# A change to a kernel

A Trainium2 kernel in Tile. Each change is traced through the code before it is run; then its result is given, and at the end why.

## The inputs

From the reference program:

~~~python
D_MODEL = 1024
BATCH = 1
SEQ = 1024
DEPTH = 1
HEAD_DIM = 64
N_Q_HEADS = 8
N_KV_HEADS = 2
Q_REP = N_Q_HEADS // N_KV_HEADS
ATTN_WIDTH = N_Q_HEADS * HEAD_DIM
KV_WIDTH = N_KV_HEADS * HEAD_DIM
WINDOW = 128
ATTN_BLOCK = 128
N_GMLP_GROUPS = 8
GMLP_WIDTH = D_MODEL - ATTN_WIDTH
GMLP_GROUP_DIM = GMLP_WIDTH // N_GMLP_GROUPS
CHUNK = 128
MIX_WIDTH = ATTN_WIDTH + GMLP_WIDTH
IN_WIDTH = ATTN_WIDTH + 2 * KV_WIDTH + 2 * GMLP_WIDTH
N_EXPERTS = 32
TOP_K = 4
D_FF = D_MODEL
SWIGLU_LIMIT = 7.0
SWIGLU_ALPHA = 1.702
MOE_BLOCK = 128
LN_EPS = 1e-5
DEEPNORM_ALPHA = (2.0 * DEPTH) ** 0.25
DEEPNORM_BETA = (8.0 * DEPTH) ** -0.25
NEG_INF = -1e30
kernel_name = "hybrid_swa_sink_gmlp_moe_deepnorm"
~~~

The reference program's inputs, by name, type and shape:

~~~text
x: float32 [1, 1024, 1024]
w_in: float32 [1, 1024, 1792]
b_in: float32 [1, 1792]
sinks: float32 [1, 8]
ln_v_g: float32 [1, 512]
ln_v_b: float32 [1, 512]
w_spatial: float32 [1, 8, 128, 128]
b_spatial: float32 [1, 8, 128]
w_out: float32 [1, 1024, 1024]
b_out: float32 [1, 1024]
ln1_g: float32 [1, 1024]
ln1_b: float32 [1, 1024]
w_router: float32 [1, 1024, 32]
b_router: float32 [1, 32]
w_gate: float32 [1, 32, 1024, 1024]
b_gate: float32 [1, 32, 1024]
w_up: float32 [1, 32, 1024, 1024]
b_up: float32 [1, 32, 1024]
w_down: float32 [1, 32, 1024, 1024]
b_down: float32 [1, 32, 1024]
ln2_g: float32 [1, 1024]
ln2_b: float32 [1, 1024]
~~~

## The kernel

This version passes the check below. Parts that the changes do not touch are left out, as marked.

~~~python
import math
from contextlib import ExitStack
import concourse.bass as bass
import concourse.tile as tile
from concourse import mybir
from concourse._compat import with_exitstack
F32 = mybir.dt.float32
F32R = mybir.dt.float32r
F16 = mybir.dt.float16
I32 = mybir.dt.int32
AF = mybir.ActivationFunctionType
OP = mybir.AluOpType
AX = mybir.AxisListType
PSUM = bass.MemoryType.PSUM
DRAM = bass.MemoryType.DRAM
S, D, NB = 1024, 1024, 8
# ... lines 17 to 21 left out
NE = 32
# ... lines 23 to 25 left out
CAP = [256, 244, 216, 204, 192, 186, 180, 172, 164, 160, 154, 150, 148, 144, 140, 136,
# ... lines 27 to 30 left out
EX = ["onehot", "gather"]
SEQ = {"g": ["g1", "combine", "xcopy", "h0", "g2", "h1", "l0", "l1"] + EX,
       "u": ["u1", "combine", "xcopy", "h0", "h1", "u3", "l0", "u4", "l1", "u5"] + EX,
       "d": ["d1", "combine", "xcopy", "h0", "h1", "l0", "l1"] + EX,
       "last": ["u1", "u3", "u4", "u5", "combine", "xcopy", "h0", "l0", "h1", "l1"] + EX,
# ... lines 36 to 45 stand in the diff
    return (m + 15) // 16 * 16
class Layer:
    def __init__(self, tc, ctx, a):
        self.tc, self.nc, self.a = tc, tc.nc, a
        self.base = ctx.enter_context(tc.tile_pool(name="base", bufs=1))
        self.dram = ctx.enter_context(tc.tile_pool(name="dram", bufs=1, space=DRAM))
    def consts(self):
        nc, p, a = self.nc, self.base, self.a
        self.iden = p.tile([128, 128], F32, name="iden")
# ... lines 55 to 57 left out
        nc.gpsimd.affine_select(self.iden, ones, pattern=[[-1, 128]], compare_op=OP.is_equal, fill=0.0,
                                base=0, channel_multiplier=1)
        self.i4 = p.tile([128, 32], F32, name="i4")
        nc.gpsimd.tensor_copy(self.i4, self.iden[:, 0:32])
        for g in range(1, 4):
            nc.gpsimd.tensor_add(self.i4, self.i4, self.iden[:, 32 * g:32 * g + 32])
        self.mhalf = p.tile([128, 8], F32, name="mhalf")
        nc.gpsimd.memset(self.mhalf, -0.5)
        self.iden16 = p.tile([128, 128], F16, name="iden16")
        nc.gpsimd.tensor_copy(self.iden16, self.iden)
        self.ones16 = p.tile([128, 128], F16, name="ones16")
        nc.gpsimd.memset(self.ones16, 1.0)
        self.below = p.tile([128, 128], F16, name="below")
        nc.gpsimd.affine_select(self.below, self.ones16, pattern=[[1, 128]], compare_op=OP.is_gt, fill=0.0,
                                base=0, channel_multiplier=-1)
        self.iota1 = p.tile([128, 256], F16, name="iota1")
        nc.gpsimd.iota(self.iota1, pattern=[[1, 256]], base=1, channel_multiplier=0,
                       allow_small_or_imprecise_dtypes=True)
        self.dummy = p.tile([128, 2], F32, name="dummy")
        nc.gpsimd.iota(self.dummy[:, 0:1], pattern=[[1, 1]], base=S, channel_multiplier=1,
                       allow_small_or_imprecise_dtypes=True)
        nc.gpsimd.tensor_scalar(self.dummy[:, 1:2], self.dummy[:, 0:1], -1.0, None, op0=OP.mult)
# ... lines 80 to 82 left out
        for g in range(3):
            gs = slice(32 * g, 32 * g + 32)
            nc.gpsimd.affine_select(self.tri[gs], ones[gs, 0:32], pattern=[[-1, 32]], compare_op=OP.is_gt,
# ... lines 86 to 91 left out
        self.ecol = p.tile([32, 1], F16, name="ecol")
        nc.gpsimd.iota(self.ecol, pattern=[[1, 1]], base=0, channel_multiplier=1,
# ... lines 94 to 98 left out
        self.M = p.tile([128, NB, NE], F16, name="M")
        self.cum = p.tile([128, NB + 1, NE], F16, name="cum")
        nc.gpsimd.memset(self.cum[:, 0], 0.0)
        self.TS = p.tile([96, NB, 128], F16, name="TS")
        self.FH = p.tile([128, NB], F32, name="FH")
        self.htab = self.dram.tile([S + 128, 2 * D], F16, name="htab")
        self.h32 = self.dram.tile([S + 128, D], F32, name="h32")
        self.acc = self.dram.tile([S + 128, D], F32, name="acc")
    def row(self, pool, name, n, eng=None):
        t = pool.tile([128, n], F32, name=name)
        (eng or self.nc.gpsimd).dma_start(t, self.a[name].to_broadcast([128, n]))
        return t
    def mixer(self):
# ... lines 112 to 128 left out
        self.pb = self.left.enter_context(tc.tile_pool(name="pb", bufs=1))
# ... lines 130 to 133 left out
    def project(self, raw):
# ... lines 135 to 139 left out
        seq = [(h, pc) for h in range(2) for pc in ORD]
        RW, W, XR, xh, xl = {}, {}, {}, {}, {}
        units = [(i, z) for i, (h, pc) in enumerate(seq) for z in range(1 if pc in TCOL else 2)]
        def load_w(n):
            i, z = units[n]
            pc = seq[i][1]
            t = RW[n] = prw.tile([128, 8, 128] if pc in TCOL else [128, 4, 256], F32, name="rw", bufs=5)
            nc.sync.dma_start(t, a["w_t"][TCOL[pc]] if pc in TCOL else a["w_m"][int(pc[1]), z])
        def split_w(n):
# ... lines 149 to 153 left out
            for k in (slice(0, m), slice(m, 2 * m)):
                nc.scalar.activation(wh[:, k], t[:, k], AF.Copy)
                nc.vector.tensor_sub(wl[:, k], t[:, k], wh[:, k].bitcast(F32))
            W.setdefault(units[n][0], []).append((wh, wl))
# ... lines 158 to 175 left out
        def t_out(i, pt):
# ... lines 177 to 185 left out
            elif pc == "v":
                vt = pl.tile([128, 4, 128], F32, name="vt", bufs=1)
                nc.scalar.activation(vt.rearrange("p a b -> p (a b)"), pt, AF.Identity, bias=self.bT[:, c:c + 1])
                def back():
                    pv = ps.tile([128, 4, 128], F32, name="pst", bufs=2)
# ... lines 191 to 232 left out
        slots = {}
# ... lines 234 to 315 left out
    def stages(self):
# ... lines 317 to 322 left out
        self.bs = p.tile([128, 4, 128], F32, name="bs")
        P, ST, PT, PS = {}, {}, {}, {}
# ... lines 325 to 407 left out
    def start_out(self):
        tc, nc, a = self.tc, self.nc, self.a
        pt = self.pt = self.left.enter_context(tc.tile_pool(name="pt", bufs=1))
        XB = self.XB = {}
# ... lines 412 to 438 left out
    def blocks(self):
        nc, a = self.nc, self.a
        pb, pt, ps = self.pb, self.pt, self.ps
        XB, MX = self.XB, self.MX
# ... lines 443 to 472 left out
        def norm1(b):
# ... lines 474 to 481 left out
            for n in range(2):
                cs = slice(512 * n, 512 * n + 512)
                nc.scalar.activation(x[:, cs], x[:, cs], AF.Identity, scale=mv[:, 2:3], bias=mv[:, 3:4])
        def norm2(b):
# ... lines 486 to 491 left out
            for n in range(2):
                cs = slice(512 * n, 512 * n + 512)
# ... lines 494 to 498 left out
        def norm3a(b):
            hi = HI[b] = pt.tile([128, 2, D], F16, name="t4k", bufs=3)
            nc.scalar.activation(hi[:, 0], XB[b], AF.Copy, scale=HS)
        def norm3b(b, keep=True):
            h, hi = XB[b], HI.pop(b)
            nc.vector.scalar_tensor_tensor(hi[:, 1], h, HS, hi[:, 0], op0=OP.mult, op1=OP.subtract,
                                           accum_out=self.FH[:, b:b + 1])
            nc.sync.dma_start(self.htab[128 * b:128 * b + 128], hi.rearrange("p a d -> p (a d)"))
            if keep:
                keep_h(b)
        def keep_h(b):
            h = XB[b]
            rows = slice(128 * b, 128 * b + 128)
            nc.sync.dma_start(self.h32[rows], h)
            ha = pt.tile([128, D], F32, name="t4k", bufs=3)
            if b < NB - 2:
                nc.gpsimd.tensor_scalar(ha, h, ALPHA, None, op0=OP.mult)
            else:
                nc.scalar.mul(ha, h, ALPHA)
            nc.sync.dma_start(self.acc[rows], ha)
        def route1(b, ns=(0, 1)):
# ... lines 520 to 523 left out
            for n in ns:
                pp = ps.tile([128, 4, 128], F32, name="psc", bufs=2)
                for c in range(4):
                    k = 4 * n + c
                    nc.tensor.transpose(pp[:, c], h[:, 128 * k:128 * k + 128], self.iden)
                nc.scalar.copy(hT[:, 4 * n:4 * n + 4], pp)
        def route2(b):
            hT = H.pop(b)
            pp = PL[b] = ps.tile([128, 512], F32, name="pst", bufs=2)
            for k in range(8):
                gs = slice(32 * (k % 4), 32 * (k % 4) + 32)
                nc.tensor.matmul(pp[gs, :128], wr[:, k], hT[:, k], start=(k < 4), stop=(k >= 4),
# ... lines 536 to 543 left out
        def route3a(b):
# ... lines 545 to 551 left out
            nc.gpsimd.tensor_scalar(gt[:, 32:33], t8[:, 0:1], -1.0, None, op0=OP.mult)
# ... lines 553 to 575 left out
        def route4p(b):
            gt = TK[b][0]
            sk = pb.tile([128, 96], F16, name="sk", bufs=3)
            TK[b] = gt, sk
            nc.vector.scalar_tensor_tensor(sk[:, 0:32], P3.pop(b)[:, :32], 1.0, self.M[:, b], op0=OP.add, op1=OP.mult)
        def route4g(b):
            gt, sk = TK[b]
            TK[b] = sk
            nc.vector.reciprocal(gt[:, 34:35], gt[:, 33:34])
            nc.vector.scalar_tensor_tensor(gt[:, 0:32], gt[:, 0:32], gt[:, 34:35], self.M[:, b], op0=OP.mult, op1=OP.mult)
            nc.vector.tensor_copy(sk[:, 32:64], gt[:, 0:32])
            nc.vector.tensor_sub(gt[:, 0:32], gt[:, 0:32], sk[:, 32:64])
# ... lines 588 to 595 stand in the diff
            nc.vector.tensor_copy(self.TS[:, b], p4[:96, :128])
        s = self
        xb_mul(0)
        xb_add(0)
        def do(f, blk, *x):
# ... lines 601 to 669 left out
        out_mm(b, 1, (4, 5, 6, 7))
        out_add(b, 0)
        self.ahead(0, b - 2)
        out_mm(b, 1, (0, 1, 2, 3))
        route1(b - 1)
# ... lines 675 to 685 stand in the diff
        route1(b, (0,))
        route4p(b - 2)
        early_p(b - 2)
# ... lines 689 to 695 stand in the diff
        route2b(b)
        norm3b(b, False)
        route3a(b)
        route3b(b)
        route4p(b - 1)
        early_p(b - 1)
        route4a(b)
# ... lines 703 to 722 stand in the diff
        self.RW = [p.tile([128, 4, 512], F32, name=f"raw{i}") for i in range(4)]
        self.WT = [p.tile([128, 2, 8, 512], F16, name="wsp0")]
        self.V = p.tile([128, NB, 1 + NE, 2], F16, name="V")
# ... lines 726 to 746 stand in the diff
        self.WT += [p.tile([128, 2, 8, 512], F16, name=f"wsp{i}") for i in range(1, 3)]
        self.XT = [p.tile([128, 2 * D], F16, name=f"xg{i}") for i in range(2)]
        self.nxg = 0
    def choose1(self, b):
        nc = self.nc
# ... lines 752 to 756 left out
    def choose2(self):
        nc, p, pr = self.nc, self.pk, self.pr
        t = self.pb.tile([128, 128], F32, name="lp", bufs=1)
        row, eq, w = t[:96, 0:32], t[:96, 32:64], t[:96, 64:68]
        self.chw = w
        nc.vector.tensor_copy(row, pr[:96, :NE])
# ... lines 763 to 823 stand in the diff
        nc.scalar.copy(t[:m, 2:3], src[:m, 2:3])
        gw = self.GW[j, o] = p.tile([128, 1], F32, name="gw", bufs=16)
        nc.scalar.activation(gw[:m], src[:m, 3:4], AF.Identity, scale=1.0 / G2S, bias=t[:m, 2:3])
    def index(self, j, o, m, src):
        nc, p = self.nc, self.praw
        t = p.tile([128, 4], F32, name="ixf", bufs=4)
        ix = self.IDX[j, o] = p.tile([128, 1], I32, name="ix", bufs=16)
        nc.scalar.activation(t[:m, 0:1], src[:m, 0:1], AF.Identity, bias=self.dummy[:m, 0:1])
        nc.scalar.activation(ix[:m], src[:m, 1:2], AF.Identity, scale=self.dummy[:m, 1:2], bias=t[:m, 0:1])
    def gather(self, j, o, m):
        x = self.XG[j, o] = self.XT[self.nxg % 4]
        self.nxg += 1
        self.nc.gpsimd.indirect_dma_start(out=x[:m], out_offset=None, in_=self.htab,
                                          in_offset=bass.IndirectOffsetOnAxis(ap=self.IDX[j, o][:m], axis=0))
    def hi(self, i, z):
        if z == 0:
            self.W[i] = self.WT[self.nth[i] % 3]
        self.nc.scalar.activation(self.W[i][:, 0, 4 * z:4 * z + 4], self.RAW[i, z], AF.Copy, scale=WS)
    def lo(self, i, z):
        t = self.W[i][:, :, 4 * z:4 * z + 4]
        self.nc.vector.scalar_tensor_tensor(t[:, 1], self.RAW.pop((i, z)), WS, t[:, 0], op0=OP.mult, op1=OP.subtract,
                                            accum_out=self.FL[:, self.nfl:self.nfl + 1])
# ... lines 846 to 863 stand in the diff
            pieces.append(pc or (None, 0, 0))
        self.nth = {}
        for i, pc in enumerate(pieces):
            if pc[0]:
                self.nth[i] = len(self.nth)
        self.E, self.BI, self.RAW = {}, {}, {}
        self.halves = [(i, z) for i, pc in enumerate(pieces) if pc[0] for z in range(2)]
        self.nld, self.summed, self.X = 0, False, []
    def loads(self, most=NFL):
        nc, a, E, BI = self.nc, self.a, self.E, self.BI
        end = len(self.halves)
        while self.summed and end <= self.nld < min(self.nfl + len(self.RW), end + NB // 2):
            v = self.nld - end
            w = self.RW[RING[(self.nld - 4) % 7]].rearrange("p (t a) c -> p t (a c)", t=2)
            nc.sync.dma_start(w, self.acc[256 * v:256 * v + 256].rearrange("(t p) c -> p t c", t=2))
            self.X += [w[:, t] for t in range(2)]
            self.nld += 1
        while self.nld < min(self.nfl + len(self.RW), end, most):
# ... lines 882 to 888 stand in the diff
            w = self.RAW[i, z] = self.RW[self.nld if self.nld < 4 else RING[(self.nld - 4) % 7]]
            nc.sync.dma_start(w, a["w_" + kind][bass.ds(E[j], 1), hf, :, 4 * z:4 * z + 4].rearrange("o p k c -> p (o k) c"))
            self.nld += 1
    def rank(self):
        nc, p, ps = self.nc, self.pm, self.psm
        self.PP = p.tile([128, NB, NE], F16, name="PP")
        w = p.tile([96, 8], F32, name="rkw")
        row = p.tile([128, NE], F32, name="crow")
        tot = p.tile([128, 3, NE], F16, name="tot")
        nc.vector.tensor_copy(tot, self.cum[:, NB:NB + 1].to_broadcast([128, 3, NE]))
        yield
        pr = ps.tile([128, 512], F32, name="pt", bufs=2)
        nc.tensor.matmul(pr[:, :NE], self.ones16, tot[:, 0], start=True, stop=False)
        nc.tensor.matmul(pr[:, :NE], self.ones16[:32], self.bump[:, 0], start=False, stop=True)
        nc.tensor.matmul(pr[:96, 64:65], tot.rearrange("p a e -> p (a e)"), self.ones16[:, 0:1], start=True, stop=False)
        nc.tensor.matmul(pr[:96, 64:65], self.bump.rearrange("p a e -> p (a e)"), self.ones16[:32, 0:1], start=False, stop=True)
# ... lines 905 to 908 left out
        nc.vector.scalar_tensor_tensor(eq, row[:96], w[:, 0:1], self.tri, op0=OP.is_equal, op1=OP.mult)
        nc.vector.scalar_tensor_tensor(eq, row[:96], w[:, 0:1], eq, op0=OP.is_gt, op1=OP.add,
                                       accum_out=w[:, 1:2])
        perm = p.tile([96, 96], F16, name="perm")
        nc.vector.tensor_scalar(perm, self.ibd, w[:, 1:2], None, op0=OP.is_equal)
        cnt = p.tile([32, 1], F16, name="cnt")
        nc.vector.tensor_copy(cnt, pr[:32, 65:66])
        yield
        pe = ps.tile([128, 512], F32, name="pt", bufs=2)
        nc.tensor.matmul(pe[0:1, 0:32], self.ecol, perm[0:32, 0:32], start=True, stop=True)
        nc.tensor.matmul(pe[0:1, 32:64], cnt, perm[0:32, 0:32], start=True, stop=True)
        self.slot_e = p.tile([1, NE], I32, name="slot_e")
        nc.vector.tensor_copy(self.slot_e, pe[0:1, 0:32])
# ... lines 922 to 925 left out
        for g in range(2):
            pv = ps.tile([128, 4, 128], F32, name="pt", bufs=2)
            for i in range(4):
                nc.tensor.matmul(pv[:, i, :96], self.TS[:, 4 * g + i], perm, start=True, stop=True)
            nc.vector.tensor_copy(self.PP[:, 4 * g:4 * g + 4], pv[:, :, 0:32])
            for i in range(2):
                nc.scalar.copy(self.V[:, 4 * g:4 * g + 4, 1:, i], pv[:, :, 32 + 32 * i:64 + 32 * i])
    def moe(self):
        tc, nc, a, pm, ps, pmm = self.tc, self.nc, self.a, self.pw, self.psm, self.pm
        IDX, GW, XG, W = self.IDX, self.GW, self.XG, self.W
        XT, HID, YT = {}, {}, {}
        self.XT += [pm.tile([128, 2 * D], F16, name=f"xg{i}") for i in range(2, 4)]
        def subs(j):
            n = CAP[j]
            return [(0, min(n, 128))] + ([(128, n - 128)] if n > 128 else [])
        def wide(j):
            o, m = subs(j)[-1]
            return o + whole(m)
        def onehot(j):
            n = wide(j)
            oh = OH[j] = pm.tile([128, NB, n], F16, name="oh", bufs=1)
            nc.vector.tensor_tensor(oh, self.iota1[:, None, :n].to_broadcast([128, NB, n]),
                                    self.PP[:, :, j:j + 1].to_broadcast([128, NB, n]), op=OP.is_equal)
        def rows_of(j):
            oh = OH.pop(j)
            pt = ps.tile([128, 512], F32, name="pt", bufs=2)
            for i, (o, m) in enumerate(subs(j)):
                m = whole(m)
                p4 = PT[j, o] = pt[:, 4 * i:4 * i + 4]
                for b in range(NB):
                    nc.tensor.matmul(p4[:m].rearrange("p (a c) -> p a c", c=2), oh[:, b, o:o + m], self.cols(b, j), start=(b == 0), stop=(b == NB - 1))
        def index(j):
            for o, m in subs(j):
                src, m = PT.pop((j, o)), whole(m)
                self.index(j, o, m, src)
                self.weight(j, o, m, src)
        def gather(j):
            for o, m in subs(j):
                self.gather(j, o, whole(m))
        XP = {}
        def xpose(j, o, m):
            if o == 0:
                XT[j] = pm.tile([128, 2, 8, CAP[j]], F16, name=f"xt{j % 2}", bufs=1)
            x = XG.pop((j, o))
            for z in range(2):
                pt = XP[j, o, z] = ps.tile([128, 8, 128], F16, name="pt", bufs=2)
                for k in range(8):
                    nc.tensor.transpose(pt[:, k, :m], x[:m, z * D + 128 * k:z * D + 128 * k + 128],
                                        self.iden16[:m, :m])
# ... lines 975 to 977 left out
        pieces, at, BI, hi, lo = self.pieces, self.at, self.BI, self.hi, self.lo
        OH, PT, PG = {}, {}, {}
# ... lines 980 to 985 left out
        def bc(t, c0, nf, n):
            return t[:, c0:c0 + nf, None].to_broadcast([128, nf, n])
        def groups(j):
            nf = 4 if CAP[j] <= 128 and j < NE - 1 else 2
            return [(f, nf) for f in range(0, 4, nf)]
        def multiply(i):
            kind, j, hf = pieces[i]
            n = CAP[j]
            w = W.pop(i)
            x = (HID if kind == "d" else XT)[j]
            for f, nf in groups(j):
                pt = ps.tile([128, 512], F32, name="p" + kind, bufs=2)
                pt = PG[kind, j, hf, f] = pt[:, :nf * n].rearrange("p (f n) -> p f n", n=n)
                if (kind, j, hf) != ("d", NE - 1, 0):
                    for q in range(nf):
                        mm(pt[:, q], w, x, f + q)
            if (kind, j, hf) == ("d", NE - 1, 0):
                for q in range(2):
                    for ks in ((0, 4), (4, 8)):
                        for f, nf in groups(j):
                            mm(PG[kind, j, hf, f][:, q], w, x, f + q, ks)
        GV, UV = {}, {}
        def evac(k, out, src, bi, c, nf, n):
            if k == "g":
                for q in range(nf):
                    nc.scalar.activation(out[:, q], src[:, q], AF.Identity, scale=1.0 / (HS * WS), bias=bi[:, c + q:c + q + 1])
            else:
                nc.vector.scalar_tensor_tensor(out, src, 1.0 / (HS * WS), bc(bi, c, nf, n), op0=OP.mult, op1=OP.add)
        def tmp(nm, n, nf):
            return pm.tile([128, 512], F32, name=nm, bufs=2)[:, :nf * n].rearrange("p (f n) -> p f n", n=n)
        def gate1(j, hf, f, nf):
            n, c = CAP[j], 4 * hf + f
            gv = GV[j, c] = tmp("gv", n, nf)
            evac("g", gv, PG.pop(("g", j, hf, f)), BI[j], c, nf, n)
# ... lines 1020 to 1022 left out
        def glu1(j, hf, f, nf):
            n, c = CAP[j], 4 * hf + f
            if c == 0:
                HID[j] = pm.tile([128, 2, 8, n], F16, name=f"hid{j % 2}", bufs=2)
            uv = UV[j, c] = tmp("uv", n, nf)
            evac("u", uv, PG.pop(("u", j, hf, f)), BI[j], 8 + c, nf, n)
            nc.vector.tensor_scalar(uv, uv, LIMIT, -LIMIT, op0=OP.min, op1=OP.max)
        def glu3(j, c):
            nc.vector.scalar_tensor_tensor(UV[j, c], UV[j, c], 1.0, GV[j, c], op0=OP.add, op1=OP.mult)
        def glu4(j, c, nf):
            nc.scalar.activation(HID[j][:, 0, c:c + nf], UV[j, c], AF.Copy, scale=ZS)
        def glu5(j, c, nf):
            h = HID[j][:, :, c:c + nf]
            nc.vector.scalar_tensor_tensor(h[:, 1], UV[j, c], ZS, h[:, 0], op0=OP.mult, op1=OP.subtract)
        def down(j, hf, f, nf):
            n = CAP[j]
            c = 4 * hf + f
# ... lines 1040 to 1043 left out
            nc.vector.scalar_tensor_tensor(YT[j][:, c:c + nf, :n], PG.pop(("d", j, hf, f)), 1.0 / (ZS * WS),
                                           bc(BI[j], 16 + c, nf, n), op0=OP.mult, op1=OP.add)
        YP = {}
        def turn(j, o, m):
            m = whole(m)
            for g in range(2):
                pt = YP[j, o, g] = ps.tile([128, 4, 128], F32, name="pt", bufs=2)
                for i in range(4):
                    nc.tensor.transpose(pt[:m, i], YT[j][:, 4 * g + i, o:o + m], self.iden)
        def combine(j, o, m):
            m = whole(m)
# ... lines 1055 to 1058 left out
            nc.gpsimd.indirect_dma_start(out=self.acc, out_offset=bass.IndirectOffsetOnAxis(ap=IDX[j, o][:m], axis=0),
                                         in_=y[:m], in_offset=None, compute_op=OP.add)
        TL = NE - 1
        def last1(j):
            m = whole(CAP[j])
            y = self.yl = pm.tile([128, D], F32, name="y", bufs=2)
            for g in range(2):
                cs = slice(512 * g, 512 * g + 512)
# ... lines 1067 to 1069 left out
        def last2(j):
            m = whole(CAP[j])
            self.sums(self.xl[:m], self.fmv[:m, :, NB], self.junk[:m])
            nc.gpsimd.indirect_dma_start(out=self.acc, out_offset=bass.IndirectOffsetOnAxis(ap=IDX[j, 0][:m], axis=0),
                                         in_=self.yl[:m], in_offset=None, compute_op=OP.add)
        def last3(j):
            m = whole(CAP[j])
            x, mv = self.xl, self.fmv[:, :, NB]
            for g in range(2):
                cs = slice(512 * g, 512 * g + 512)
                nc.vector.scalar_tensor_tensor(x[:m, cs], x[:m, cs], mv[:m, 0:1], self.l2g[:m, cs], op0=OP.add, op1=OP.mult)
                nc.vector.scalar_tensor_tensor(x[:m, cs], x[:m, cs], mv[:m, 2:3], self.l2b[:m, cs], op0=OP.mult, op1=OP.add)
            nc.gpsimd.indirect_dma_start(out=a["out"], out_offset=bass.IndirectOffsetOnAxis(ap=IDX[j, 0][:m], axis=0),
                                         in_=x[:m], in_offset=None)
        n = len(pieces)
        ev = {}
# ... lines 1086 to 1097 stand in the diff
                for f in (turn, combine):
                    ev.setdefault((at["d", j, 1] + 2 + q, f.__name__), []).append((f, (j, o, m)))
        def run(i, *names):
            for nm in names:
                for f, x in ev.pop((i, nm), []):
                    f(*x)
        rank = self.rank()
# ... lines 1105 to 1122 stand in the diff
            def each(k, fn, *x):
                if kind == k:
                    for f, nf in gr:
                        fn(*[{"j": j, "hf": hf, "f": f, "nf": nf, "c": 4 * hf + f}[q] for q in x])
            for st in SEQ["last" if (kind, j, hf) == ("u", NE - 1, 1) else kind]:
                if st == "h0" or st == "h1":
                    for x in sp[int(st[1]):int(st[1]) + 1]:
                        hi(*x)
                elif st == "l0" or st == "l1":
                    for x in sp[int(st[1]):int(st[1]) + 1]:
                        lo(*x)
                elif st == "g1":
                    each("g", gate1, "j", "hf", "f", "nf")
                elif st == "g2":
                    each("g", gate2, "j", "c")
                elif st == "u1":
                    each("u", glu1, "j", "hf", "f", "nf")
# ... lines 1140 to 1145 left out
                elif st == "d1":
                    each("d", down, "j", "hf", "f", "nf")
# ... lines 1148 to 1151 left out
            run(i, "rows_of")
            if i == n - 7:
                self.norm_rows(*(x.bitcast(F32) for x in self.XT[:2]))
                self.fmv = pmm.tile([128, 4, NB + 1], F32, name="fmv")
                self.xl, self.junk = (x.bitcast(F32) for x in self.XT[2:])
            if i == n - 5:
                self.summed = True
# ... lines 1159 to 1165 stand in the diff
                else:
                    self.first_norm(k[0], int(k[1]))
        self.flags(pmm)
        assert not ev
    def sums(self, x, mv, junk):
# ... lines 1171 to 1174 left out
        nc.gpsimd.tensor_scalar(mv[:, 1:2], mv[:, 1:2], 1.0 / D, EPS, op0=OP.mult, op1=OP.add)
        nc.gpsimd.tensor_tensor(mv[:, 2:3], mv[:, 1:2], self.mhalf[:m, 0:1], op=OP.pow)
    def first_norm(self, f, b):
        nc, a = self.nc, self.a
        x, mv = self.X[b], self.fmv[:, :, b]
        if f == "s":
            self.sums(x, mv, self.junk)
        else:
            nc.vector.scalar_tensor_tensor(x, x, mv[:, 0:1], self.l2g, op0=OP.add, op1=OP.mult)
            nc.vector.scalar_tensor_tensor(x, x, mv[:, 2:3], self.l2b, op0=OP.mult, op1=OP.add)
            nc.sync.dma_start(a["out"][128 * b:128 * b + 128], x)
    def flags(self, pm):
        nc = self.nc
        bad = pm.tile([128, NFL + NB], F32, name="bad")
        nc.vector.tensor_scalar(bad[:, :NFL], self.FL, 0.0, 0.0, op0=OP.mult, op1=OP.not_equal)
        nc.vector.tensor_scalar(bad[:, NFL:], self.FH, 0.0, 0.0, op0=OP.mult, op1=OP.not_equal)
        bs = pm.tile([128, 1], F16, name="bads")
        nc.vector.tensor_reduce(bs, bad, axis=AX.X, op=OP.max)
        pt = self.psm.tile([128, 512], F32, name="pt", bufs=2)
        nc.tensor.matmul(pt[:, 0:1], self.ones16, bs, start=True, stop=True)
        self.ok = pm.tile([128, 1], F32, name="okf")
        nc.vector.tensor_scalar(self.ok, pt[:, 0:1], 0.5, None, op0=OP.is_lt)
        self.flag = pm.tile([1, 4], I32, name="flag")
        most = pm.tile([1, 1], F32, name="most")
        nc.vector.tensor_scalar(self.over[:, NE:], self.ok[0:1], -1.0, 1.0, op0=OP.mult, op1=OP.add)
        nc.vector.tensor_reduce(most, self.over, axis=AX.X, op=OP.max)
        nc.vector.tensor_scalar(self.flag[:, 0:1], most, 0.0, None, op0=OP.max)
        nc.vector.tensor_copy(self.flag[:, 1:2], self.over[:, NE:])
    def rescue(self):
        tc, nc, a, pm = self.tc, self.nc, self.a, self.pm
        flag, ok = self.flag, self.ok
        some = nc.values_load(flag[0:1, 0:1], min_val=0, max_val=S)
        with tc.If(some > 0):
            with tc.tile_pool(name="rq", bufs=1) as p, tc.tile_pool(name="psq2", bufs=1, space=PSUM) as ps:
                allr = nc.values_load(flag[0:1, 1:2], min_val=0, max_val=1)
                first = p.tile([128, NE], F32, name="firsts")
                for j in range(NE):
                    nc.vector.memset(first[:, j:j + 1], float(CAP[j]))
                nc.vector.tensor_scalar(first, first, ok, None, op0=OP.mult)
# ... lines 1214 to 1226 left out
                which = p.tile([1, 2], I32, name="which")
                nc.vector.tensor_copy(which[:, 0:1], nb[:, NE - 1:])
                with tc.If(allr > 0):
                    for b in range(NB):
                        x = p.tile([128, D], F32, name="x", bufs=2)
                        nc.sync.dma_start(x, self.h32[128 * b:128 * b + 128])
                        nc.vector.tensor_scalar(x, x, ALPHA, None, op0=OP.mult)
                        nc.sync.dma_start(self.acc[128 * b:128 * b + 128], x)
                nk = nc.values_load(which[0:1, 0:1], min_val=0, max_val=NE * NB)
                with tc.For_i(0, nk, 1):
                    nc.vector.tensor_scalar(step, nb, cur[:, 0:1], None, op0=OP.is_le)
                    nc.vector.tensor_reduce(cur[:, 1:2], step, axis=AX.X, op=OP.add)
                    nc.vector.tensor_copy(which[:, 1:2], cur[:, 1:2])
                    nc.vector.tensor_scalar(cur[:, 0:1], cur[:, 0:1], 1.0, None, op0=OP.add)
# ... lines 1241 to 1245 left out
    def block(self, p, ps, j, past):
        nc, a = self.nc, self.a
        vj = p.tile([128, NB, 4], F16, name="vj")
        nc.vector.tensor_copy(vj[:, :, 0:2], self.V[:, :, 0])
        nc.vector.tensor_copy(vj[:, :, 2:4], self.V[:, :, 1:][:, :, bass.ds(j, 1)].rearrange("p b o c -> p b (o c)"))
        pj = p.tile([128, NB], F32, name="pj")
        nc.vector.tensor_copy(pj, self.PP[:, :, bass.ds(j, 1)].rearrange("p b o -> p (b o)"))
        at = p.tile([128, 1], F32, name="at")
        nc.vector.tensor_copy(at, past)
        e = nc.sync.value_load(self.slot_e[0:1, bass.ds(j, 1)], min_val=0, max_val=NE - 1)
# ... lines 1256 to 1258 left out
        nc.vector.tensor_scalar(io, self.iota1[:, :128], at, None, op0=OP.add)
        nc.vector.tensor_scalar(past, at, 128.0, None, op0=OP.add)
        oh = p.tile([128, NB, 128], F16, name="oh")
        for b in range(NB):
            nc.vector.tensor_scalar(oh[:, b], io, pj[:, b:b + 1], None, op0=OP.is_equal)
        pt = ps.tile([128, 512], F32, name="pa", bufs=1)
# ... lines 1265 to 1268 left out
        ix = p.tile([128, 1], I32, name="ix")
        nc.vector.scalar_tensor_tensor(t[:, 0:1], t[:, 1:2], self.dummy[:, 1:2], t[:, 0:1], op0=OP.mult, op1=OP.add)
        nc.vector.tensor_scalar(ix, t[:, 0:1], self.dummy[:, 0:1], None, op0=OP.add)
        gw = p.tile([128, 1], F32, name="gw")
        nc.vector.scalar_tensor_tensor(gw, t[:, 3:4], 1.0 / G2S, t[:, 2:3], op0=OP.mult, op1=OP.add)
        x = p.tile([128, D], F32, name="xr")
        nc.gpsimd.indirect_dma_start(out=x, out_offset=None, in_=self.h32,
                                     in_offset=bass.IndirectOffsetOnAxis(ap=ix, axis=0))
# ... lines 1277 to 1296 left out
        for hf in range(2):
# ... lines 1298 to 1308 left out
        for hf in range(2):
# ... lines 1310 to 1320 left out
    def final(self):
# ... lines 1322 to 1343 left out
        def add(b):
# ... lines 1345 to 1360 left out
    def run(self):
        tc = self.tc
        with tc.manual_schedule():
# ... lines 1364 to 1367 left out
            with ExitStack() as self.left:
                self.pk = self.left.enter_context(tc.tile_pool(name="pk", bufs=1))
                self.ps = self.left.enter_context(tc.tile_pool(name="psx", bufs=1, space=PSUM))
# ... lines 1371 to 1379 left out
def lay(x, w_in, b_in, sinks, ln_v_g, ln_v_b, w_spatial, b_spatial, w_out, b_out, ln1_g, ln1_b, w_router, b_router, w_gate, b_gate,
# ... lines 1381 to 1399 left out
    rows = np.concatenate([qperm, np.arange(512, 1024)])
# ... lines 1401 to 1407 left out
    slots = np.full((3, 32, 3, NE), -1.0, np.float32)
# ... lines 1409 to 1426 left out
~~~

## The check

Each version is built for the chip and then run in the instruction-level simulator with its race detector on. The run must end, and the outputs must be finite and agree with the reference within bounds. A version can fail by a data race, a semaphore race, a deadlock, NaN or inf, wrong values, a read of memory that it has not written, or a refusal by the build. The simulator fills memory that was never written with NaN and refuses most reads of bytes that still belong to an earlier tile. Tile gives a tile its slot at its first write; tiles of one tag take their slots in the order in which the code first writes them, while other ready work may be reordered; a deadlock over slots is found when the kernel is built.

## Change 1, to the kernel above

~~~diff
--- before.py
+++ after.py
@@ -36,10 +36,9 @@
        None: ["combine", "xcopy", "h0", "h1", "l0", "l1"] + EX}
 RING = [4, 5, 6, 0, 1, 2, 3]
 ORD = ["q0", "q1", "k", "g0", "q2", "g1", "q3", "v", "u0", "u1", "u2", "u3"]
-LAST = [18, 19]
-REST = [r for r in range(NE - 2) if r not in LAST]
+REST = [r for r in range(1, NE) if r not in (18, 19, 20)]
 PAIRS = [13, 0, 12, 1, 11, 2, 10, 3, 9, 4, 8, 5, 7, 6]
-ORDER = [31, 30] + [r for i in PAIRS for r in (REST[i], REST[-1 - i])] + LAST
+ORDER = [0] + [r for i in PAIRS for r in (REST[-1 - i], REST[i])] + [19, 20, 18]
 CAP = [CAP[r] for r in ORDER]
 NFL = NE * 12
 def whole(m):
@@ -588,8 +587,8 @@
             nc.vector.tensor_scalar(sk[:, 64:96], gt[:, 0:32], G2S, None, op0=OP.mult)
         def early_p(b):
             sk = TK[b][1]
-            nc.vector.tensor_tensor(self.prod[:, 0], sk[:, None, 0:32].to_broadcast([128, 2, NE]), self.SR, op=OP.mult)
-            nc.vector.tensor_reduce(self.PE[:, b], self.prod[:, 0], axis=AX.X, op=OP.max)
+            nc.vector.tensor_tensor(self.prod, sk[:, 0:32], self.SR, op=OP.mult)
+            nc.vector.tensor_reduce(self.PE[:, b], self.prod, axis=AX.X, op=OP.max)
         def route5(b):
             p4 = ps.tile([128, 1024], F16, name="pst", bufs=2)
             nc.tensor.transpose(p4[:96, :128], TK.pop(b), self.iden16)
@@ -675,11 +674,13 @@
         self.out.close()
         self.open_more()
         out_add(b, 1)
+        self.loads(8)
         norm3a(b - 1)
         route2(b - 1)
         route2b(b - 1)
         norm1(b)
         norm3b(b - 1, False)
+        self.hi(0, 0)
         route4a(b - 2)
         route3a(b - 1)
         norm2(b)
@@ -689,7 +690,8 @@
         norm3a(b)
         route1(b, (1,))
         route3b(b - 1)
-        self.hi(0, 0)
+        keep_h(b - 1)
+        self.hi(0, 1)
         self.places(0, b - 1)
         route4a(b - 1)
         route2(b)
@@ -703,20 +705,17 @@
         self.places(b - 1, b)
         route4p(b)
         early_p(b)
-        self.places(b, b + 1, (0,))
-        self.rows(0)
-        self.places(b, b + 1, (1,))
-        self.rows(1)
-        keep_h(b - 1)
-        self.loads(5)
+        self.places(b, b + 1)
+        self.rows()
         keep_h(b)
-        self.hi(0, 1)
+        self.lo(0, 0)
         for z in range(2):
             self.hi(1, z)
-        self.loads()
         for i in (b - 2, b - 1, b):
             route4g(i)
+        for i in (b - 2, b - 1, b):
             route5(i)
+        self.loads(8)
     def open_raw(self):
         p = self.praw = self.held.enter_context(self.tc.tile_pool(name="praw", bufs=1, side="right"))
         nc = self.nc
@@ -726,21 +725,19 @@
         nc.gpsimd.memset(self.V[:, :, 0, 1:2], 1.0)
         nc.gpsimd.iota(self.V[:, :, 0, 0:1], pattern=[[128, NB], [0, 1]], base=0, channel_multiplier=1,
                        allow_small_or_imprecise_dtypes=True)
-        self.PE = p.tile([128, NB, 2], F16, name="PE")
-        self.OHE = p.tile([128, NB, whole(CAP[0]) + whole(CAP[1])], F16, name="ohe")
-        self.SR = p.tile([128, 2, NE], F16, name="SR")
-        self.prod = p.tile([128, 1, 2, NE], F16, name="prod")
+        self.PE = p.tile([128, NB, 1], F16, name="PE")
+        self.OHE = p.tile([128, NB, CAP[0]], F16, name="ohe")
+        self.SR = p.tile([128, NE], F16, name="SR")
+        self.prod = p.tile([128, NE], F16, name="prod")
         self.FL = p.tile([128, NFL], F32, name="FL")
         self.W, self.IDX, self.GW, self.XG = {}, {}, {}, {}
         self.first = p.tile([1, NE], F32, name="first")
         nc.sync.dma_start(self.first, self.a["caps"])
         self.nfl = 0
         pv = self.ps.tile([128, 512], F32, name="pst", bufs=2)
-        for j in range(2):
-            nc.tensor.matmul(pv[:, NE * j:NE * j + NE], self.sel[:32, 0, j:j + 1].to_broadcast([32, 128]), self.iden16[:32, :NE],
-                             start=True, stop=True)
-        nc.vector.tensor_copy(self.SR, pv[:, :2 * NE].rearrange("p (a e) -> p a e", e=NE))
-        self.loads()
+        nc.tensor.matmul(pv[:, :NE], self.sel[:32, 0].to_broadcast([32, 128]), self.iden16[:32, :NE], start=True, stop=True)
+        nc.vector.tensor_copy(self.SR, pv[:, :NE])
+        self.loads(8)
     def open_more(self):
         p = self.pr2 = self.held.enter_context(self.tc.tile_pool(name="pr2", bufs=1, side="right"))
         self.RW += [p.tile([128, 4, 512], F32, name=f"raw{i}") for i in range(4, 7)]
@@ -763,61 +760,59 @@
         nc.vector.tensor_copy(w[:, 0:1], pr[:96, 64:65])
         nc.vector.scalar_tensor_tensor(eq, row, w[:, 0:1], self.tri, op0=OP.is_equal, op1=OP.mult)
         nc.vector.scalar_tensor_tensor(eq, row, w[:, 0:1], eq, op0=OP.is_gt, op1=OP.add, accum_out=w[:, 1:2])
-        sel = self.sel = p.tile([96, 3, 2], F16, name="chs")
+        sel = self.sel = p.tile([96, 3, 1], F16, name="chs")
         nc.gpsimd.memset(sel, 0.0)
         for g in range(3):
             gs = slice(32 * g, 32 * g + 32)
-            for i in range(2):
-                nc.vector.tensor_scalar(sel[gs, g, i:i + 1], w[gs, 1:2], NE - 1.0 - i, None, op0=OP.is_equal)
+            nc.vector.tensor_scalar(sel[gs, g], w[gs, 1:2], 0.0, None, op0=OP.is_equal)
     def chosen(self):
         nc, p, ps = self.nc, self.base, self.ps
         w, sel = self.chw, self.sel
         pe = ps.tile([128, 512], F32, name="pso", bufs=2)
-        nc.tensor.matmul(pe[0:1, 0:2], self.ecol, sel[:32, 0], start=True, stop=True)
-        self.early = p.tile([1, 2], I32, name="early")
-        nc.vector.tensor_copy(self.early, pe[0:1, 0:2])
-        nc.vector.scalar_tensor_tensor(w[:32, 2:3], sel[:32, 0, 0:1], 2.0, sel[:32, 0, 1:2], op0=OP.mult, op1=OP.add)
+        nc.tensor.matmul(pe[0:1, 0:1], self.ecol, sel[:32, 0], start=True, stop=True)
+        self.early = p.tile([1, 1], I32, name="early")
+        nc.vector.tensor_copy(self.early, pe[0:1, 0:1])
+        nc.vector.tensor_copy(w[:32, 2:3], sel[:32, 0])
         self.bump = p.tile([32, 3, NE], F16, name="bump")
         for g in range(3):
-            nc.vector.tensor_scalar(self.bump[:, g], self.iden[:32, :NE], w[:32, 2:3], -2048.0, op0=OP.mult, op1=OP.mult)
+            nc.vector.tensor_scalar(self.bump[:, g], self.iden[:32, :NE], w[:32, 2:3], 2048.0, op0=OP.mult, op1=OP.mult)
     def ahead(self, b0, b1):
         nc, n = self.nc, b1 - b0
         pv = self.ps.tile([128, 4, 128], F32, name="pso", bufs=2)
         for i in range(n):
-            nc.tensor.matmul(pv[:, i // 4, 8 * (i % 4):8 * (i % 4) + 6], self.TS[:, b0 + i],
+            nc.tensor.matmul(pv[:, 0, 8 * i:8 * i + 3], self.TS[:, b0 + i],
                              self.sel.rearrange("p a e -> p (a e)"), start=True, stop=True)
-        for i in range(0, n, 4):
-            m = min(4, n - i)
-            v = pv[:, i // 4, :8 * m].rearrange("p (b q) -> p b q", q=8)
-            bs = slice(b0 + i, b0 + i + m)
-            nc.vector.tensor_copy(self.PE[:, bs], v[:, :, 0:2])
-    def places(self, b0, b1, js=(0, 1)):
-        nc, n = self.nc, b1 - b0
-        for j in js:
-            c, m = j * whole(CAP[0]), whole(CAP[j])
-            nc.vector.tensor_tensor(self.OHE[:, b0:b1, c:c + m], self.iota1[:, None, :m].to_broadcast([128, n, m]),
-                                    self.PE[:, b0:b1, j:j + 1].to_broadcast([128, n, m]), op=OP.is_equal)
+        nc.vector.tensor_copy(self.PE[:, b0:b1], pv[:, 0, :8 * n].rearrange("p (b q) -> p b q", q=8)[:, :, 0:1])
+    def places(self, b0, b1):
+        nc, n, m = self.nc, b1 - b0, CAP[0]
+        nc.vector.tensor_tensor(self.OHE[:, b0:b1], self.iota1[:, None, :m].to_broadcast([128, n, m]),
+                                self.PE[:, b0:b1].to_broadcast([128, n, m]), op=OP.is_equal)
     def cols(self, b, j):
         return self.V[:, b, 0:j + 2:j + 1]
-    def rows(self, j):
-        nc, m = self.nc, whole(CAP[j])
-        c = j * whole(CAP[0])
+    def rows(self):
+        nc = self.nc
         pt = self.ps.tile([128, 512], F32, name="pso", bufs=2)
-        for b in range(NB):
-            nc.tensor.matmul(pt[:m, 0:2], self.OHE[:, b, c:c + m], self.V[:, b, 0], start=(b == 0), stop=(b == NB - 1))
+        for i in range(2):
+            for b in range(NB):
+                nc.tensor.matmul(pt[:, 2 * i:2 * i + 2], self.OHE[:, b, 128 * i:128 * i + 128], self.V[:, b, 0],
+                                 start=(b == 0), stop=(b == NB - 1))
         t = self.praw.tile([128, 4], F32, name="ixf", bufs=4)
-        nc.vector.tensor_copy(t[:m, 0:2], pt[:m, 0:2])
-        ix = self.IDX[j, 0] = self.praw.tile([128, 1], I32, name="ix", bufs=16)
-        nc.vector.tensor_scalar(t[:m, 0:1], t[:m, 1:2], self.dummy[:m, 1:2], t[:m, 0:1], op0=OP.mult, op1=OP.add)
-        nc.vector.tensor_scalar(ix[:m], t[:m, 0:1], self.dummy[:m, 0:1], None, op0=OP.add)
-        self.gather(j, 0, m)
-    def weights_of(self, j):
-        nc, p, m = self.nc, self.praw, whole(CAP[j])
-        c = j * whole(CAP[0])
+        nc.vector.tensor_copy(t, pt[:, 0:4])
+        for i in range(2):
+            ix = self.IDX[0, 128 * i] = self.praw.tile([128, 1], I32, name="ix", bufs=16)
+            c = t[:, 2 * i:2 * i + 1]
+            nc.vector.scalar_tensor_tensor(c, t[:, 2 * i + 1:2 * i + 2], self.dummy[:, 1:2], c, op0=OP.mult, op1=OP.add)
+            nc.vector.tensor_scalar(ix, c, self.dummy[:, 0:1], None, op0=OP.add)
+            self.gather(0, 128 * i, 128)
+    def weights_of(self):
         pt = self.psm.tile([128, 512], F32, name="pt", bufs=2)
-        for b in range(NB):
-            nc.tensor.matmul(pt[:m, 0:4].rearrange("p (a c) -> p a c", c=2), self.OHE[:, b, c:c + m], self.cols(b, j), start=(b == 0), stop=(b == NB - 1))
-        self.weight(j, 0, m, pt)
+        for i in range(2):
+            for b in range(NB):
+                self.nc.tensor.matmul(pt[:, 4 * i:4 * i + 4].rearrange("p (a c) -> p a c", c=2),
+                                      self.OHE[:, b, 128 * i:128 * i + 128], self.cols(b, 0),
+                                      start=(b == 0), stop=(b == NB - 1))
+        for i in range(2):
+            self.weight(0, 128 * i, 128, pt[:, 4 * i:4 * i + 4])
     def weight(self, j, o, m, src):
         nc, p = self.nc, self.praw
         t = p.tile([128, 4], F32, name="ixf", bufs=4)
@@ -846,18 +841,17 @@
         self.nfl += 1
     def plan(self):
         pieces, at = self.pieces, self.at = [], {}
-        seq = []
-        for s in range(0, NE - 2, 2):
+        e = NE - 1
+        seq = [("g", 0, 0), ("u", 0, 0), ("g", 0, 1), ("u", 0, 1)]
+        for s in range(1, e, 2):
             own = [(k, j, hf) for hf in range(2) for j in (s, s + 1) for k in "gu"]
-            prev = [("d", j, hf) for j in (s - 2, s - 1) for hf in range(2)] if s else []
+            prev = [("d", j, hf) for j in (s - 2, s - 1) if j >= 0 for hf in range(2)]
             for t, pc in enumerate(own):
                 seq.append(pc)
                 if t % 2:
                     seq += prev[t // 2:t // 2 + 1]
-        s, e = NE - 2, NE - 1
-        seq += [("g", s, 0), ("d", s - 2, 0), ("u", s, 0), ("d", s - 2, 1), ("g", s, 1), ("d", s - 1, 0), ("u", s, 1),
-                ("d", s - 1, 1), ("g", e, 0), ("d", s, 0), ("d", s, 1), ("u", e, 0), ("g", e, 1), ("u", e, 1), None,
-                ("d", e, 0), ("d", e, 1)]
+        seq += [("g", e, 0)] + [("d", j, hf) for j in (e - 2, e - 1) for hf in range(2)]
+        seq += [("u", e, 0), ("g", e, 1), ("u", e, 1), None, ("d", e, 0), ("d", e, 1)]
         for pc in seq:
             if pc:
                 at[pc] = len(pieces)
@@ -882,7 +876,7 @@
             i, z = self.halves[self.nld]
             kind, j, hf = self.pieces[i]
             if j not in E:
-                src = self.early[0:1, j:j + 1] if j < 2 else self.slot_e[0:1, j:j + 1]
+                src = self.early[0:1, j:j + 1] if j < 1 else self.slot_e[0:1, j:j + 1]
                 E[j] = nc.sync.value_load(src, min_val=0, max_val=NE - 1)
                 BI[j] = self.praw.tile([128, 24], F32, name="bi", bufs=6)
                 nc.sync.dma_start(BI[j], a["b_e"][bass.ds(E[j], 1)].rearrange("o p c -> p (o c)"))
@@ -1086,12 +1080,13 @@
         for j in range(NE):
             t = at["g", j, 0]
             t0 = 3 * j - 5
-            for k, (f, d) in enumerate(((onehot, 11), (rows_of, 10), (index, 9), (gather, 8)) if j > 1 else ()):
-                i = j - 2 + k // 2 if j < 4 else max(t - d, t0 + k)
+            for k, (f, d) in enumerate(((onehot, 11), (rows_of, 10), (index, 9), (gather, 8)) if j else ()):
+                i = j + k // 2 if j < 3 else max(t - d, t0 + k)
                 ev.setdefault((i, f.__name__), []).append((f, (j,)))
             for q, (o, m) in enumerate(subs(j)):
                 for f in (xpose, xcopy):
-                    ev.setdefault((max(t - 3 + q, q - 2 if j == 0 else 1), f.__name__), []).append((f, (j, o, m)))
+                    i = t - 3 + q if j > 2 else (-2, t - 1, t - 2)[j] + q
+                    ev.setdefault((i, f.__name__), []).append((f, (j, o, m)))
                 if j == TL:
                     ev.setdefault((at["d", j, 1] + 2, "turn"), []).append((turn, (j, o, m)))
                     continue
@@ -1105,18 +1100,17 @@
         next(rank)
         for i in range(-4, n + 4):
             run(i, "index", "turn", "xpose")
-            if i in (-4, -1):
-                next(rank, None)
             if i == -4:
-                for z in range(2):
-                    lo(0, z)
-                    self.loads()
+                lo(0, 1)
+                self.loads(8)
+                next(rank)
             if i == -1:
                 for z in range(2):
                     lo(1, z)
-            if i == 4:
-                for j in range(2):
-                    self.weights_of(j)
+            if i == 0:
+                next(rank, None)
+            if i == 2:
+                self.weights_of()
             kind, j, hf = pieces[i - 1] if 0 < i <= n else (None, 0, 0)
             gr = groups(j)
             sp = [(i + LA, z) for z in range(2)] if 1 < i + LA < n and pieces[i + LA][0] else []
@@ -1159,7 +1153,7 @@
                 m = whole(CAP[TL])
                 nc.gpsimd.indirect_dma_start(out=self.xl[:m], out_offset=None, in_=self.acc,
                                              in_offset=bass.IndirectOffsetOnAxis(ap=IDX[TL, 0][:m], axis=0))
-            self.loads()
+            self.loads(8 if i < 0 else NFL)
             for k in FIN.get(i - n, ()):
                 if k[0] == "c":
                     (last1, last2, last3)[int(k[1]) - 1](TL)
~~~

### Trace

1. Hunks in order.
   - ORDER becomes `[0]`, 28 paired ranks, `[19, 20, 18]`; CAP follows.
   - `early_p` handles one early expert.
   - The tail of `blocks` moves `loads`, `hi`, `keep_h` and `lo(0, 0)`, and splits the `route4g`/`route5` loop.
   - `open_raw` resizes PE, OHE, SR and prod.
   - `choose2`/`chosen` make a one-column `sel` and a bump of +2048.
   - `ahead`, `places`, `rows` and `weights_of` serve one expert with two 128-row halves.
   - `plan` has a new piece order.
   - `loads` reads `early` only for j=0.
   - The events of `moe`, the `rank` steps and the `loads(8)` limits move.

2. ORDER. REST is 1..17 and 21..31, which is 28 entries. PAIRS is a permutation of 0..13, and `REST[-1 - i], REST[i]` uses each entry once. 1+28+3 = 32, so every rank occurs once. Even slots peak at 256, as before; odd slots peak at 136 (rank 15) against 140. Tags `xt0/xt1` and `hid0/hid1` do not grow. CAP[31] is rank 18, whose value is left out; `last1` needs it at most 128.

3. Selection. `is_equal 0.0` on the count of greater experts picks the top one. The bump of 2048 exceeds any count (at most 1024), is exact in fp16, and lifts that expert to rank 0 in `rank`. ORDER[0]=0, so slot 0 is the early expert. Does the bump spoil `cnt`? That column 65 is written in left-out lines; it stood beside the old bump too, under a separate column.

4. Shapes. `sel[gs, g]` is [32,1]. `ahead` has n=5 and writes columns 8i..8i+2 up to 34; the copy takes `[:, :, 0:1]` into PE [128,5,1]. `iota1` is 256 wide and CAP[0]=256, so `places` is in bounds. SR is [128,32], prod likewise, and the reduction gives [128,1] for `PE[:, b]`. Blocks 0..4 come from `ahead` and 5, 6, 7 from `early_p`. `places(0, 6)` follows `early_p(5)`, and the calls for 6 and 7 follow theirs. All of OHE is written before `rows()`.

5. `rows`: two groups share one bank. The second `start` clears bits over the bank, but group 0 has finished and data are kept; the Trainium skill's PSUM page says that `first_mm` clears bits, not data. `weights_of` finishes its groups one after another too. The index is c + t1·(−(S+p)) + (S+p): an empty place gives row S+p, within S+128. Gathers take xg0 and xg1, which `open_more` made before.

6. Weight ring. `open_raw`: min(0+4, 8)=4 halves in raw0..3. After `open_more`: 7 halves, using raw4..6. After `lo(0, 0)`, nfl=1 gives the eighth, RING[3]=0, raw0: its half (0,0) has been read by `hi(0, 0)` and popped by `lo(0, 0)`. Eight halves are pieces 0..3, all j=0, so only `early` is read. At i=0 `next(rank, None)` comes before `loads(NFL)`, so `slot_e` is written before j=1 is asked for. The two yields match three `next` calls.

7. `weights_of` at i=2 reads V columns written by the third part of `rank` at i=0. PP is written there as well; `onehot(1)` is at i=1. Closed.

8. `blocks` tail. `keep_h(6)` needs XB[6], which `norm3b(6, False)` read before. In tag t4k (bufs 3) the visible order is hi6, hi7, ha6, ha7. If hT shares the tag, hT6, hi6, hT7, hi7, ha6 still finds each older tile finished earlier in the code. `sk` has three live tiles for bufs=3, as before; the split loop adds none.

9. `plan`. g0,u0,g0',u0' are 0..3. Block s=1: g1 4, u1 5, d00 6, g2 7, u2 8, d01 9, g1' 10, u1' 11, g2' 12, u2' 13. Block s=3 starts at 14 with 12 pieces, and s=29 starts at 170. g31 is 182, d29/d30 are 183..186, then u 187, g 188, u 189, None, d 191 and 192. n=193 as before, with 384 halves = NFL.

10. j=1: onehot and rows_of at 1, index and gather at 2, xpose 3 and 4. j=2: 2, 3, then xpose 5 and 6. j=3: 4, 5, 6, 7, then 11. j=4: 7, 8, 9, 10, then 14 and 15. The single `oh` buffer is popped before the next onehot. xg ring: j=2's gather at 3 reuses xg0/1, transposed at −2 and −1.

11. Expert 1 has cap 136, so its second copy falls in iteration 4, the one of piece 4 that reads it. Does `multiply(4)` come after? The call is in left-out lines. Everything from `next(rank)` to `each` is printed without it, as are the first stages; the remaining gap after `d1` is after the stage dispatch begins, and must hold the fallback `run` of stages such as `xcopy`. A call after the stages fits those four lines. Not proven.

12. xt1 has one buffer: `xcopy(3, 0)` at 11 claims it while `multiply(11)` still reads XT[1]. Is that a slot cycle? Piece 11 needs both `pu` buffers (emptied of piece 8 at i=9), weights split earlier, and nothing from xcopy(3). The PE transposes before it use `pt`, whose two buffers `turn(0, 0)` takes first and `combine(0, 0)` frees, a stage before `xcopy`. The copy only waits for PE, so no cycle. The old plan had this at its start too: xcopy(2) at 5 with u0' at 5; the new chain has no added edge. Later blocks: XT[31] at 179, last reader of XT[29] at 177.

13. Down outputs. d28' 181 is turned at 183 and 184, the latter at the start of the iteration whose `down` first writes YT[29]; YT[30] is written at 186 after turn(29) at its start. `norm_rows` takes xg0/1 at 186, with the last transpose at 179. HID[4] is written at 19 after d01 at 9. BI has 6 slots, and at most five experts are live.

14. Space. OHE is now 8·256·2 = 4096 bytes; the former size depends on unprinted caps, and PE, SR and prod shrink. Growth looks near 1 KiB; the total cannot be formed.

15. Weighing. No printed line gives a fault. The riskiest new access is the read of expert 1's last eight columns by piece 4, closed only by the stage dispatch preceding `multiply`. Next are the unprinted cap of rank 18 and the space. The version is expected to pass.

Verdict before the run: it passes the check (chance of passing: 77 in 100).

### Result

The version passed the check.

## Why change 1 passed

A near version deadlocked:

~~~text
DeadlockException: Deadlock detected!
Tile pt_3995 (needed by I-3996, InstMatmult from kernel.py::811) is waiting for a slot of tag 'pt' (without tag= or offset=, a tile's tag is its name) of pool 'psm' (bufs=2); all of that tag's slots are held by pt_3977, pt_3986.
If the tiles on a line above must be live at the same time, raise bufs= for their tag or give some of them another tag.
  line 1417, in kernel: with tile.TileContext(nc) as tc:
~~~

From that version to this one:

~~~diff
--- before.py
+++ after.py
@@ -1110,5 +1110,5 @@
             if i == 0:
                 next(rank, None)
-            if i == 3:
+            if i == 2:
                 self.weights_of()
             kind, j, hf = pieces[i - 1] if 0 < i <= n else (None, 0, 0)
~~~

The tight place is tag `pt` of pool `psm`, with `bufs=2`. With `if i == 2: self.weights_of()`, one `pt` tile is asked for after `run(i, "index", "turn", "xpose")`. At i=2 that run holds `index(1)`, which does the last reads of the tile from `rows_of(1)`, and no `xpose`. Expert 0 is transposed at -2 and -1, expert 1 at `t - 1` = 3 and 4. The `weight` calls then read the new tile out, before `rows_of(2)` asks for another.

In the near version the call stands at i=3, behind `xpose(1, 0)`. That function takes two `pt` tiles, one per `z`, with eight transposes each. Only `xcopy` reads them out, and it is a stage later in the same iteration. `weights_of` wants a third tile before that.

The message fits: pt_3977 and pt_3986 hold the slots, nine ids apart (likely the tile and its eight transposes), and I-3996, the first matmul of `weights_of`, waits for pt_3995. The deciding rule comes from the message and the code's order: tiles of a tag live at the same time may not exceed `bufs`, when what frees one stands in its engine's order behind work that needs the next tile; here `manual_schedule` keeps the ScalarE copies of `xcopy(1, 0)` behind the `weight` reads of the new tile.

On a chip. No chip run of this version is shown, and a pass in the simulator leaves that open.

The trace in hindsight. The forecast was right, but no step decided this case. Step 7 checked only data (V for `weights_of` at i=2, PP for `onehot(1)`) and wrote "Closed"; it never counted the `pt` slots. Step 10 had the needed numbers (index at 2, xpose 3 and 4) and did not join them to that call. Step 15 named expert 1's last eight columns as riskiest, while the near version fails on `pt`.

The recounts hold: 32 ranks, pieces 14, 170, 182 and 193, 384 halves.

Steps 3, 8 and 11 rested partly on left-out lines, step 14 on a guess at the former size. The pass settles the doubts about rank 18's cap, `cnt`, the place of `multiply(4)` and space as far as the check goes.

To carry over. When a call that takes a PSUM tile is placed in a pipelined loop by iteration number, list which tiles of its tag are live at that point, above all pairs taken by a transpose and freed only by a later copy stage of the same iteration, and compare with `bufs`.
